# A change to a kernel

A Trainium2 kernel in raw Bass. Each change is traced through the code before it is run; then its result is given, and at the end why.

## The inputs

From the reference program:

~~~python
D_MODEL = 1024
BATCH = 1
SEQ = 128
DEPTH = 1
DEC_BATCH = 1
DEC_SEQ = 1024
PAST_LEN = 128
GRID_W = 64
NH = 4
DK = 128
DV = 256
D_A = NH * DV
CHUNK = 64
POOL_WINDOWS = (2, 4, 8, 16)
POOL_GROUP = 128
D_POOL = POOL_GROUP * len(POOL_WINDOWS)
D_FF = 2816
CONV_W = 3
EPS = 1e-6
IN_SIZES = (NH * DK, NH * DK, D_A, D_A, 2 * NH, 2 * NH, D_POOL, D_MODEL, D_MODEL)
IN_COLS = int(sum(IN_SIZES))
IN_SPLIT_POINTS = [int(s) for s in np.cumsum(IN_SIZES)[:-1]]
kernel_name = 'bidir_mlstm_pool_hybrid_diffusion_step'
_drawn_inputs = setup_inputs
def setup_inputs(seed: int = 0) -> dict:
    key = jax.random.key(seed)
    ks = jax.random.split(key, 32)
    nrm = lambda kk, shape, s: jax.random.normal(kk, shape, jnp.float32) * s
    gain = lambda kk, shape: 1.0 + 0.05 * jax.random.normal(kk, shape, jnp.float32)
    b_i = -1.0 + 0.1 * jax.random.normal(ks[10], (DEPTH, 2 * NH), jnp.float32)
    b_f = jnp.linspace(3.0, 6.0, 2 * NH, dtype=jnp.float32)[None, :] + 0.1 * jax.random.normal(ks[11], (DEPTH, 2 * NH), jnp.float32)
    return {
        'x_prompt': nrm(ks[0], (BATCH, SEQ, D_MODEL), 1.0),
        'x_sample': nrm(ks[1], (DEC_BATCH, DEC_SEQ, D_MODEL), 1.0),
        'state_C': nrm(ks[2], (DEC_BATCH, DEPTH, 2, NH, DK, DV), DK ** -0.5),
        'state_n': nrm(ks[3], (DEC_BATCH, DEPTH, 2, NH, DK), DK ** -0.5),
        'state_m': nrm(ks[4], (DEC_BATCH, DEPTH, 2, NH), 0.5),
        'c': nrm(ks[5], (DEC_BATCH, D_MODEL), 1.0),
        'c_ctx': nrm(ks[6], (D_MODEL,), 1.0),
        'w_ada': nrm(ks[7], (DEPTH, D_MODEL, 6 * D_MODEL), 0.5 * D_MODEL ** -0.5),
        'b_ada': nrm(ks[8], (DEPTH, 6 * D_MODEL), 0.02),
        'g_pre_mix': gain(ks[9], (DEPTH, D_MODEL)),
        'g_post_mix': gain(ks[12], (DEPTH, D_MODEL)),
        'g_pre_ffn': gain(ks[13], (DEPTH, D_MODEL)),
        'g_post_ffn': gain(ks[14], (DEPTH, D_MODEL)),
        'w_in': nrm(ks[15], (DEPTH, D_MODEL, IN_COLS), D_MODEL ** -0.5),
        'b_gates': jnp.concatenate([b_i, b_f], axis=-1),
        'g_head': gain(ks[16], (DEPTH, NH, DV)),
        'w_pool': nrm(ks[17], (DEPTH, len(POOL_WINDOWS), POOL_GROUP, POOL_GROUP), POOL_GROUP ** -0.5),
        'pool_scale': 1.0 + 0.1 * jax.random.normal(ks[18], (DEPTH, D_POOL), jnp.float32),
        'w_br_a': nrm(ks[19], (DEPTH, D_A, D_MODEL), D_A ** -0.5),
        'w_br_b': nrm(ks[20], (DEPTH, D_POOL, D_MODEL), D_POOL ** -0.5),
        'w_out': nrm(ks[21], (DEPTH, D_MODEL, D_MODEL), D_MODEL ** -0.5),
        'w_up': nrm(ks[22], (DEPTH, D_MODEL, 2 * D_FF), D_MODEL ** -0.5),
        'conv_w': nrm(ks[23], (DEPTH, CONV_W, 2 * D_FF), CONV_W ** -0.5),
        'conv_b': nrm(ks[24], (DEPTH, 2 * D_FF), 0.02),
        'w_down': nrm(ks[25], (DEPTH, D_FF, D_MODEL), D_FF ** -0.5),
    }
def setup_inputs(seed=0):
    import zlib
    import numpy as np
    out = dict(_drawn_inputs(seed))
    spreads = {}
    factors = {'state_C': 8.0,
     'state_n': 8.0,
     'state_m': 8.0,
     'g_post_mix': 3.6,
     'g_pre_ffn': 2.813,
     'g_post_ffn': 3.944,
     'g_head': 6.949,
     'conv_b': 7.567,
     'pool_scale': 2.842}
    for name, (base, spread) in spreads.items():
        noise = np.random.default_rng([zlib.crc32(name.encode()), seed]).standard_normal(out[name].shape)
        drawn = base * np.exp(spread * noise) if base else spread * noise
        out[name] = __import__('jax').numpy.asarray(drawn.astype(out[name].dtype))
    for name, factor in factors.items():
        out[name] = (out[name] * factor).astype(out[name].dtype)
    return out
~~~

## The kernel

This version passes the check below. Parts that the changes do not touch are left out, as marked.

~~~python
import numpy as np
import concourse.bass as bass
from concourse import mybir
F32 = mybir.dt.float32
F32R = mybir.dt.float32r
BF16 = mybir.dt.bfloat16
ALU = mybir.AluOpType
ACT = mybir.ActivationFunctionType
P = 128
DM = 1024
KD = DM // P
CTX = 128
LAT = 1024
T = CTX + LAT
NT = T // P
# ... lines 16 to 18 left out
NH = 4
DK = 128
DV = 256
VW = DV + 1
VP = DV + 2
# ... lines 24 to 53 left out
        at = H_POOL + g * (ROW + CTX)
# ... lines 55 to 60 left out
def plan():
    rest = [("o", j) for j in range(8)] + [("ga", j) for j in range(8)] + [("gb", j) for j in range(8)]
    mains = [("gates", 0), ("q", 0), ("v", 0), ("v", 1)] + [("u", g) for g in range(4)]
    mains += [("k", 0)]
    seg_start = len(mains)
# ... lines 66 to 72 stand in the diff
        mains += seg
    return mains, seg_start
def build(nc, x_prompt, x_sample, state_C, state_n, state_m, c, c_ctx, w_ada, b_ada, g_pre_mix, g_post_mix,
          g_pre_ffn, g_post_ffn, w_in, b_gates, g_head, w_pool, pool_scale, w_br_a, w_br_b, w_out, w_up,
          conv_w, conv_b, w_down, consts, y_prompt, y_sample, new_C, new_n, new_m):
    mains, SEG = plan()
    NM = len(mains)
    POOL_SPLIT = {SEG + NT * (NH - 1) + 5 + n: groups for n, groups in enumerate(((0,), (1,), (2, 3)))}
    NORM_AT = {SEG + NT * (h + 1) + 1: h for h in range(NH - 1)}
    NORM_AT[NM - 1] = NH - 1
    RS = 3
    LS = 5
    GSLOTS = 3
    SEEN = (NT - 1) // 2
    HALF = SEEN + 1
# ... lines 88 to 95 left out
    S_BR = NM
# ... lines 97 to 117 left out
    def pool_steps(m):
        groups = [mains[m - 2][1]] if m >= 2 and mains[m - 2][0] == "u" and m < SEG else []
# ... lines 120 to 156 left out
    def unit_done_q(s):
        return main_q(s, NB - 1) + 1
    def values_q(h):
        return unit_done_q(mains.index(("v", 2 * h + 1)))
    base = [(nc.sbuf_base + 63) // 64 * 64]
    def place(name, shape, dt=F32, at=None):
        size = int(np.prod(shape[1:])) * (2 if dt == BF16 else 4)
        off = base[0] if at is None else at
        if at is None:
            base[0] += (size + 31) // 32 * 32
        return nc.alloc_sbuf_tensor_at(name, shape, dt, offset=off)
# ... lines 168 to 177 left out
    HH0 = base[0]
# ... lines 179 to 181 left out
    ring_lo = place("ring_lo", [P, RS, 1024], F32R)
    raw = place("raw", [P, RS, 1024])
    R = base[0]
# ... lines 185 to 191 stand in the diff
            kT[i] = kT[0]
            VT0 = base[0]
            base[0] += 4 * T
        vaug[i] = place(f"vaug{i}", [P, NT, VW])
        if i == 0:
            SC0 = base[0]
            work = [place(f"work{j}", [P, T]) for j in range(2)]
        HM1 = base[0]
        hm[i] = place(f"hm{i}", [P, NT, DV])
    stage = [place(f"stage{i}", [P, T]) for i in range(2)]
    base_of_gates = base[0]
    kw_lo = place("kw_lo", [P, 2, P], F32R)
# ... lines 204 to 223 stand in the diff
    coef_rows = place("coef_rows", [32, P], at=base[0] - 1024)
    ones = place("ones", [P, 1])
    ones_pair = place("ones_pair", [P, 2], F32R)
    mask = place("mask", [P, 2, P], BF16)
    assert base[0] <= nc.sbuf_usable_end, (base[0], nc.sbuf_usable_end)
# ... lines 229 to 253 left out
    pT_hi = place("pT_hi", [P, 4, T], F32R, at=R)
    pF = place("pF", [P, 4, T], at=SC0)
    pT_lo = place("pT_lo", [P, 4, T], F32R, at=SC0)
# ... lines 257 to 320 left out
    ps = nc.alloc_psum_tensor("ps", [P, 8, 512], F32)
# ... lines 322 to 337 left out
    S = nc.alloc_semaphore
# ... lines 339 to 346 left out
    done0, evac0 = S("done0"), S("evac0")
# ... lines 348 to 350 left out
    act_seq, dve_seq, pool_seq = S("act_seq"), S("dve_seq"), S("pool_seq")
# ... lines 352 to 357 left out
    att_scores, att_cached, att_exps, att_weights = S("att_scores"), S("att_cached"), S("att_exps"), S("att_weights")
    att_values, att_outputs, att_state = S("att_values"), S("att_outputs"), S("att_state")
    state_in, new_state_stored, new_m_stored = S("state_in"), S("new_state_stored"), S("new_m_stored")
    head_squares, head_roots, hscaled = S("head_squares"), S("head_roots"), S("hscaled")
    stored, head_stored = [S("stored0"), S("stored1")], [S("head_stored0"), S("head_stored1")]
    pooled_in, pooled_hi_done, pooled_lo_done = S("pooled_in"), S("pooled_hi_done"), S("pooled_lo_done")
# ... lines 364 to 480 left out
        elif p in (3, 4) and n % NC % 2 == p - 3:
            combine_no["f", n % NC + 6 * NC] = len(combine_no) + 1
    done_at, at = {}, NT
# ... lines 484 to 491 left out
    summed_at, c22_at, at = {}, {}, NT
# ... lines 493 to 528 left out
    def evac_main(act, q0, dst, scale, after_first, last=0):
        for b in range(NB):
            act.wait_ge(done0, q0 + b + 1)
            act.activation(dst[:, b * BW:(b + 1) * BW], ps[:, b, 0:BW], ACT.Copy, scale=scale).then_inc(evac0, 1)
            if b == last:
                after_first()
    def free_slot(eng, s):
        if s < RS or s in (RU + 1, RU + 2):
            return
        if s - RS < S_BR:
            eng.wait_ge(done0, unit_done_q(s - RS + (s - RS < NM and mains[s - RS][0] == "v" and mains[s - RS][1] % 2 == 0)))
# ... lines 540 to 549 left out
    def quarter_tiles(eng, done, k, before, lo=0, hi=8):
# ... lines 551 to 563 left out
    with nc.Block() as block:
        @block.sync
        def _(sp):
# ... lines 567 to 594 left out
            def gates_load(x):
# ... lines 596 to 598 left out
                if x >= GSLOTS:
                    sp.wait_ge(att_state, 2 * (x - GSLOTS + 1))
                h, i = x // NT, x % NT
                for d, cx in enumerate(step_tiles(i)):
                    sp.dma_start(GE[:, x % GSLOTS, d, :, :], z_gates[d, h, cx].partition_broadcast(P)).then_inc(gates_in[x % GSLOTS], 16)
# ... lines 604 to 764 left out
            sp.wait_ge(new_state_stored, 16 * 4 * NH)
            sp.wait_ge(new_m_stored, 32)
        @block.gpsimd
        def _(pool):
# ... lines 769 to 790 left out
            for h in range(NH):
                if h:
                    pool.wait_ge(att_outputs, 18 * h)
                for d in range(2):
                    pool.dma_start(Cst[:, d, 0:DV], state_C[0, 0, d, h]).then_inc(state_in, 16)
                    pool.dma_start(Cst[:, d, DV:VW], state_n[0, 0, d, h].rearrange("(r c) -> r c", c=1)).then_inc(state_in, 16)
                pool.wait_ge(att_state, 18 * h + 2)
                for d in range(2):
                    pool.dma_start(new_C[0, 0, d, h], Cctx[:, d, 0:DV]).then_inc(new_state_stored, 16)
                    pool.dma_start(new_n[0, 0, d, h].rearrange("(r c) -> r c", c=1), Cctx[:, d, DV:VW]).then_inc(new_state_stored, 16)
                if h:
                    pool.wait_ge(evac0, values_q(min(h + 1, NH - 1)))
# ... lines 803 to 811 left out
                if h == NH - 1:
                    pool.wait_ge(evac0, 3 * use_of[("hm", 2 * (NH - 2) + 1)] + 3)
                    for g in range(4):
                        pool.wait_ge(*store_of[("pool", g)])
                        pool.dma_start(pF[:, g, :], Z["pool"][g]).then_inc(pooled_in, 16)
            for w, (what, d) in enumerate(loads):
                if w == 0:
                    pool.wait_ge(att_state, 2 * (NT * NH - 1))
                if w == 1:
                    pool.wait_ge(mod_rows_stored, 16 * ROWS)
                    pool.dma_start(mod_rows[:, :], z_mod.rearrange("a (c p) -> (a c) p", p=P)).then_inc(mod_rows_in, 16)
                    pool.wait_ge(att_outputs, 2 * NT * NH)
                    pool.wait_ge(att_state, 2 * NT * NH)
                    pool.wait_ge(new_state_stored, 16 * 4 * NH)
                pool.wait_ge(*store_of[(what, d)])
                if w >= LS:
                    last, e = loads[w - LS]
                    if last == "gb":
                        pool.wait_ge(evac1, NB * (e + 1))
                    elif last in ("o", "hm"):
                        pool.wait_ge(tile_used, HEAD_ORDER.index(e) + 1)
# ... lines 833 to 897 left out
        def _(pe):
            def take0(q):
                if q >= 3:
                    pe.wait_ge(evac0, q - 2)
# ... lines 902 to 1011 left out
            for b in range(NB):
                q = 3 * use_of["gates"] + b
                take0(q)
                pe.wait_ge(evac0, RQ * (b + 1))
                for j in range(TB):
                    mm = pe.transpose(ps[:, b, j * P:(j + 1) * P], gate_tok[:, b * TB + j, :], ident[:, :])
                mm.then_inc(done0, 1)
# ... lines 1019 to 1026 stand in the diff
                        pe.wait_ge(att_weights, NT * (h - 1) + HALF)
                        pe.wait_ge(att_cached, SEEN * h)
                if i >= 1:
                    pe.wait_ge(att_weights, NT * h + i)
                if i >= 2:
                    pe.wait_ge(att_cached, SEEN * h + i - 1)
                for d, cx in enumerate(step_tiles(i)):
                    if i or d == 0:
                        tok = slice(cx * P, (cx + 1) * P)
                        pe.matmul(ps[:, bank, d * P:(d + 1) * P], kT[v][:, tok], qT[v][:, tok], start=True, stop=True)
                        mm = pe.transpose(ps[:, bank, (2 + d) * P:(3 + d) * P], kT[v][:, tok], ident[:, :])
                mm.then_inc(att_scores, 1)
            def attention_values(h, i, d):
# ... lines 1040 to 1042 left out
                pe.wait_ge(att_weights, e + 1)
                if i == 0 and d == 0:
                    pe.wait_ge(evac0, values_q(h))
                if i == 1 and d == 0:
                    pe.wait_ge(state_in, 64 * (h + 1))
                if e and d == 0:
                    pe.wait_ge(att_outputs, 2 * e)
                    pe.wait_ge(att_state, 2 * e)
                n = d if i else 0
# ... lines 1052 to 1059 stand in the diff
                    mm = pe.matmul(ps[:, KV_BANK[d], 0:VP], kw_lo[:, d, :], v_hi[:, n, :], start=False, stop=True)
                mm.then_inc(att_values, 1)
            def value_product(m, half, b):
                r = (m - half) % RS
                assert r + 1 < RS
                for j, t in enumerate(VALUE_TILES[half][b]):
                    out = ps[:, b, j * DV:(j + 1) * DV].rearrange("p (a b) -> p a b", b=P)
# ... lines 1067 to 1083 left out
            for m, (kind, idx) in enumerate(mains):
                seg = m - SEG
                if m in TURN_AT:
                    hm_turn(*TURN_AT[m])
# ... lines 1088 to 1094 stand in the diff
                    ada_sum(ADA0)
                pe.wait_ge(lo_ready, m + 2 if kind == "v" and idx % 2 == 0 else m + 1)
                for b in range(NB):
                    take0(q0 + b)
                    if b == 2 and m > RU and m in ADA_AT:
                        pe.wait_ge(evac0, q0 + 1)
                    if kind == "v":
                        value_product(m, idx % 2, b).then_inc(done0, 1)
                    else:
                        block_product(ps[:, b, 0:BW], m, b, KD, H_hi, H_lo).then_inc(done0, 1)
# ... lines 1105 to 1110 stand in the diff
                    if m < NM - 1:
                        attention_values(seg // NT, seg % NT, 0)
                    attention_values(seg // NT, seg % NT, 1)
# ... lines 1114 to 1122 left out
                if m == SEG - 3:
# ... lines 1124 to 1129 left out
            for d in range(KD):
                s = S_BR + d
                if d == 0:
                    pe.wait_ge(pooled_lo_done, 4)
                    pe.wait_ge(att_weights, NT * NH)
                pe.wait_ge(lo_ready, s + 1)
                for b in range(NB):
                    if b == NB - 1 and d == 0:
                        pe.wait_ge(att_outputs, 2 * NT * NH)
                    if d:
                        pe.wait_ge(evac1, 3 * (d - 1) + b + 1)
                    block_product(ps[:, 3 + b, 0:BW], s, b, 4, pT_hi, pT_lo).then_inc(done1, 1)
# ... lines 1142 to 1245 left out
            def down_tile(n, t):
                p, j = down_cell(n)
                d = n % DR
                if j == 0:
# ... lines 1250 to 1255 left out
                    elif p == 2:
                        pe.wait_ge(first_copied, TILE_ORDER.index(t) + 1)
# ... lines 1258 to 1301 left out
            def first_up(half, b):
                bank, done = ((0, done0), (3, done1))[half]
                r = (S_FF + half) % RS
                if b == 0:
                    pe.wait_ge(lo_ready, S_FF + half + 1)
                    pe.wait_ge(evac2, NT) if half else pe.wait_ge(evac0, Q_FF)
# ... lines 1308 to 1330 left out
        def _(act):
            seq = [0]
            def link(ins):
                seq[0] += 1
                ins.then_inc(act_seq, 1)
                act.wait_ge(act_seq, seq[0])
            def hi_split(s):
# ... lines 1338 to 1343 left out
                act.activation(split_of(s)[0][:, 0:w], raw[:, n % RS, 0:w], ACT.Copy).then_inc(hi_ready, 1)
            def ff_hi(j):
# ... lines 1346 to 1354 left out
                act.activation(ring_hi[:, r, :], raw[:, n0 % RS, :], ACT.Copy).then_inc(hi_ready, 1)
# ... lines 1356 to 1369 left out
            def row_copy(n):
                act.wait_ge(row_done, n + 1)
                act.activation(ada_row[:, n, :], ps[0:2, ROW_BANK[n], :], ACT.Copy).then_inc(row_read, 1)
# ... lines 1373 to 1376 left out
            act.activation(vT[:, :], ps[:, 7, 0:NV], ACT.Copy).then_inc(vec_done, 1)
# ... lines 1378 to 1396 left out
            def query_evac(b):
                act.wait_ge(done0, RQ * b + 1)
                act.activation(qT[0][:, b * BW:(b + 1) * BW], ps[:, RQ * b % 3, 0:BW], ACT.Copy, scale=QSCALE).then_inc(evac0, 1)
            def value_evac(t):
# ... lines 1401 to 1405 left out
                act.activation(gate_tok[:, t, :].rearrange("p (g c) -> p g c", c=32)[:, :, 0:4],
                               ps[:, q % 3, DV:DV + 16].rearrange("p (g c) -> p g c", c=4), ACT.Copy).then_inc(evac0, 1)
            def gate_evac(b):
# ... lines 1409 to 1413 left out
                act.activation(Gt[1][0:GR, tok], ps[64:64 + GR, b, 0:BW], ACT.Identity, bias=gbias[0:GR, 1:2]).then_inc(evac0, 1)
            def value_hi(j):
                n = raw_n(2 + j)
                act.wait_ge(landed[n % RS], 16 * (n // RS + 1))
                act.activation(value_part(j, "hi"), value_part(j, "raw"), ACT.Copy).then_inc(hi_ready, 1)
# ... lines 1419 to 1446 left out
            act.wait_ge(evac0, 3 * use_of["gates"] + NB)
# ... lines 1448 to 1455 left out
            def put(item, q_end):
                w = stage_no[item]
                act.wait_ge(evac0, q_end)
                act.dma_start(Z[item[0]][item[1]], stage[w % 2][:, :]).then_inc(stored[w % 2], 16)
            def evac_copy(q0, dst, scale=None, func=ACT.Copy):
                for b in range(NB):
# ... lines 1462 to 1467 left out
                    act.activation(out, src, func, **kw_).then_inc(evac0, 1)
# ... lines 1469 to 1477 left out
            def value_rounding(h, i):
                v = h % 2
                if h == 0 and i == 0:
                    act.wait_ge(g_rows_stored, 32)
                    act.activation(v_hi[:, :, DV:VP], vaug[0][:, 0:2, DV:VW].to_broadcast([P, 2, VP - DV]), ACT.Copy)
                else:
                    act.wait_ge(att_values, 2 * (h * NT + i))
                if i == 0:
                    act.wait_ge(evac0, values_q(h))
                    act.activation(v_hi[:, 0, 0:DV], vaug[v][:, 0, 0:DV], ACT.Copy).then_inc(v_rounded, 1)
                else:
                    for d, cx in enumerate(step_tiles(i)):
                        ins = act.activation(v_hi[:, d, 0:DV], vaug[v][:, cx, 0:DV], ACT.Copy)
                    ins.then_inc(v_rounded, 1)
            def hm_norm(h):
                act.wait_ge(att_outputs, 18 * (h + 1))
                for t in range(NT):
                    if t:
                        act.wait_ge(head_squares, NT * h + t)
                    out = ps[:, 7, 0:DV] if h == NH - 1 else SC[:, SEEN - 1, 0:2, :].rearrange("p a b -> p (a b)")
# ... lines 1498 to 1502 left out
            for m, (kind, idx) in enumerate(mains):
                seg = m - SEG
# ... lines 1505 to 1526 left out
                if m == SEG - 2:
                    act.wait_ge(gate_rows_ready, 1)
                    link(act.activation(Gt[7][0:GR, :], Gt[7][0:GR, :], ACT.Exp))
                    for d in range(2):
                        act.dma_start(z_gates[d, :, :, 1, :], gate_row_tiles(7, d)).then_inc(e_rows_stored, 16)
                def exps():
                    e = seg + 1
                    if m > RU and m in ADA_AT:
                        act.wait_ge(evac0, q0 + 1)
                        act.dma_start(z_mod[rows_by(m) - 1:rows_by(m), :], mod_row[:, :]).then_inc(mod_rows_stored, 16)
                    if 0 <= e < NT * NH:
                        act.wait_ge(gate_args, e + 1)
                        w = GE[:, e % GSLOTS, :, 0, :]
                        act.activation(w, w, ACT.Exp).then_inc(att_exps, 1)
# ... lines 1541 to 1546 stand in the diff
                elif kind == "u":
                    act.wait_ge(group_pooled, max(idx, 1))
                    for b in range(NB):
                        act.wait_ge(done0, q0 + b + 1)
                        lo = b * BW
                        if b == 0:
                            act.activation(padded[idx % 2][:, CTX_AT:CTX_AT + CTX], ps[:, b, 0:CTX], ACT.Copy)
                            lo = CTX
                        r0, nr = (lo - CTX) // ROW, ((b + 1) * BW - lo) // ROW
                        act.activation(latent_rows(padded[idx % 2], LAT_AT)[:, r0:r0 + nr, :],
                                       ps[:, b, lo - b * BW:BW].rearrange("p (r c) -> p r c", c=ROW), ACT.Copy).then_inc(evac0, 1)
                elif kind == "v":
# ... lines 1559 to 1562 left out
                    for b, own in enumerate(VALUE_TILES[idx % 2]):
                        act.wait_ge(done0, q0 + b + 1)
                        act.activation(vaug[idx // 2 % 2][:, own[0]:own[-1] + 1, 0:DV],
                                       ps[:, b, 0:len(own) * DV].rearrange("p (t c) -> p t c", c=DV), ACT.Copy).then_inc(evac0, 1)
# ... lines 1567 to 1574 left out
                if seg >= 0 and 1 <= seg % NT < HALF:
                    act.wait_ge(att_weights, seg + 1)
                    parts = 2 if seg % NT == 1 else 4
                    act.activation(SC[:, seg % NT - 1, 0:parts, :], ps[:, 3, 0:parts * P].rearrange("p (a b) -> p a b", b=P),
                                   ACT.Copy).then_inc(att_cached, 1)
# ... lines 1580 to 1587 left out
                if m == SEG - 1:
                    exps()
                if m == SEG - 3:
                    act.wait_ge(gate_cols_done, 1)
                    for src, dst, f, sc_ in ((3, a_tok, ACT.Copy, 1.0), (4, en_tok, ACT.Exp, -1.0)):
                        for d in range(2):
                            ins = act.activation(dst[:, :, d, :], ps[:, src, 0:NT * GR].rearrange("p (t r) -> p t r", r=GR)
                                                 [:, :, 32 * d:32 * d + NH], f, scale=sc_)
                    ins.then_inc(gate_cols_ready, 1)
                for g in POOL_SPLIT.get(m, ()):
                    act.wait_ge(pooled_in, 64)
                    act.activation(pT_hi[:, g, :], pF[:, g, :], ACT.Copy).then_inc(pooled_hi_done, 1)
                if m == NM - 1:
                    sig("gb", 0)
                if m in NORM_AT:
                    hm_norm(NORM_AT[m])
                    if m == NM - 1:
                        hm_roots(NORM_AT[m])
            for d in range(KD):
# ... lines 1607 to 1616 left out
                act.activation(H_hi[:, k, :], tiles[:, w % LS, :], ACT.Copy).then_inc(head_hi_done, 1)
# ... lines 1618 to 1629 left out
            for b in range(NB):
# ... lines 1631 to 1634 left out
                for k in range(KD):
                    act.activation(H_hi[:, k, tok], mixF[:, k, tok], ACT.Copy).then_inc(mix_hi_done, 1)
# ... lines 1637 to 1661 left out
            def up_hi_split(s, i):
# ... lines 1663 to 1682 left out
                act.activation(up_hi[i][:, :], src, ACT.Copy).then_inc(up_hi_done, 1)
# ... lines 1684 to 1713 left out
            def hold(s):
# ... lines 1715 to 1717 left out
                act.activation(split_half(held["g1"][:, :]), pair_bank(SLOT_BANK[7 * s % 4]), ACT.Copy).then_inc(product_held, 1)
# ... lines 1719 to 1803 left out
            def first_copies():
                for n, t in enumerate(TILE_ORDER):
                    act.wait_ge(done2, done_at[0, t])
                    act.activation(c12[:, t, :], ps[:, SET[0][t], :], ACT.Copy).then_inc(first_copied, 1)
                act.wait_ge(done2, done_at[0, "c"])
                act.activation(c0[0][:, :], ps[:, SET[1][0], :], ACT.Copy).then_inc(first_copied, 1)
# ... lines 1810 to 1823 left out
                    sum_squares("rest", t, half_tile(t, 1 if t < 5 else 0), stat)
            def root(t):
                act.wait_ge(final_means, mean_of["rest", t])
# ... lines 1827 to 1852 left out
        def _(dve):
            seq = [0]
            def link(ins):
                seq[0] += 1
                ins.then_inc(dve_seq, 1)
                dve.wait_ge(dve_seq, seq[0])
            def sub_hi(out, full, hi):
                return dve.tensor_tensor(out, full, hi.bitcast(F32), ALU.subtract)
            def lo_split(s):
# ... lines 1862 to 1868 left out
                sub_hi(lo[:, 0:w], raw[:, n % RS, 0:w], hi[:, 0:w]).then_inc(lo_ready, 1)
            def ff_lo(j):
                n0, r = N_FF + j, (S_FF + j) % RS
                dve.wait_ge(hi_ready, S_FF + j)
                sub_hi(ring_lo[:, r, :], raw[:, n0 % RS, :], ring_hi[:, r, :]).then_inc(lo_ready, 1)
# ... lines 1874 to 1880 left out
            sub_hi(gate_lo, wgate[:, :, :], gate_hi).then_inc(lo_ready, 1)
            def first_coef(half):
# ... lines 1883 to 1885 left out
                for at in (lo, KD + lo):
                    ins = dve.tensor_tensor(modT[:, at:at + 4, :], pairs(2 * at), rows(V_BADA + at, 4), ALU.add)
# ... lines 1888 to 1919 left out
            def norm_split(n0, tile, slots, b, ks=range(KD), direct=True):
                for k in ks:
# ... lines 1922 to 1926 left out
                    sub_hi(H_lo[:, k, tok], tile[:, w % slots, :], H_hi[:, k, tok]).then_inc(h_split_done, 1)
            def value_lo(j):
                dve.wait_ge(hi_ready, 2 + j)
                sub_hi(value_part(j, "lo"), value_part(j, "raw"), value_part(j, "hi")).then_inc(lo_ready, 1)
# ... lines 1931 to 1971 left out
            def gate_arguments(e):
                h, i = e // NT, e % NT
                dve.wait_ge(gates_in[e % GSLOTS], 32 * (e // GSLOTS + 1))
                for d, cx in enumerate(step_tiles(i)):
                    row = GE[:, e % GSLOTS, d, 0, :]
                    ins = dve.scalar_tensor_tensor(out=row, in0=row, scalar=a_tok[:, cx, d, h:h + 1], in1=mask[:, d, :],
                                                   op0=ALU.add, op1=ALU.add)
                ins.then_inc(gate_args, 1)
            def attention_weights(h, i):
                e = h * NT + i
                v, bank = h % 2, 3
                W, E = GE[:, e % GSLOTS, :, 0, :], GE[:, e % GSLOTS, :, 1, :]
                dve.wait_ge(att_exps, e + 1)
                if i < HALF:
                    dve.wait_ge(att_scores, HALF * h + i + 1)
                    part = lambda n: ps[:, bank, n * P:(n + 1) * P]
                else:
                    dve.wait_ge(att_cached, SEEN * (h + 1))
                    part = lambda n: SC[:, NT - 1 - i, n, :]
                if 1 <= i < HALF:
                    dve.tensor_tensor(Pt[:, :, :], ps[:, bank, 0:2 * P].rearrange("p (a b) -> p a b", b=P), W, ALU.mult)
                else:
                    for d in range(2):
                        dve.tensor_tensor(Pt[:, d, :], part(0 if i == 0 else 1 - d), W[:, d, :], ALU.mult)
# ... lines 1996 to 2001 stand in the diff
                    link(dve.tensor_scalar(kw_hi[:, d, :], part(n), W[:, d, last:last + 1], None, ALU.mult))
                    dve.scalar_tensor_tensor(out=kw_lo[:, d, :], in0=part(n), scalar=W[:, d, last:last + 1],
                                             in1=kw_hi[:, d, :].bitcast(F32), op0=ALU.mult, op1=ALU.subtract)
                if i == NT - 1:
                    link(ins)
                link(dve.tensor_copy(Pt_hi[:, :, :], Pt[:, :, :]))
                sub_hi(Pt_lo[:, :, :], Pt[:, :, :], Pt_hi[:, :, :])
                dve.wait_ge(v_rounded, e + 1)
                if i == 0:
                    ins = sub_hi(v_lo[:, 0, :], vaug[v][:, 0, 0:DV], v_hi[:, 0, 0:DV])
                else:
                    for d, cx in enumerate(step_tiles(i)):
                        ins = sub_hi(v_lo[:, d, :], vaug[v][:, cx, 0:DV], v_hi[:, d, 0:DV])
                ins.then_inc(att_weights, 1)
            def attention_outputs(h, i, d):
# ... lines 2017 to 2019 left out
                last = (1 - d) * (P - 1)
                dve.wait_ge(att_values, 2 * e + d + 1)
                if i == 0:
                    if h:
# ... lines 2024 to 2030 stand in the diff
                                                 op0=ALU.mult, op1=ALU.max)
                if i == NT - 1:
                    lower.then_inc(att_state, 1)
                    dve.wait_ge(att_state, 2 * e + d + 1)
                else:
                    link(lower)
                link(dve.tensor_tensor(den, ps[:, 5 + d, DV:VW], den, ALU.max))
                link(dve.reciprocal(rec, den))
                if (i == 0 and d == 0) or 1 <= i <= 4:
                    dve.tensor_scalar(hd[:, cx, :], ps[:, 5 + d, 0:DV], rec, None, ALU.mult).then_inc(att_outputs, 1)
                else:
                    dve.scalar_tensor_tensor(out=hd[:, cx, :], in0=ps[:, 5 + d, 0:DV], scalar=rec, in1=hd[:, cx, :],
                                             op0=ALU.mult, op1=ALU.add).then_inc(att_outputs, 1)
            def ada_products(a):
# ... lines 2045 to 2047 left out
                for k in range(KD):
                    w = raw[:, n % RS, k * P:(k + 1) * P]
                    for cond in range(2):
# ... lines 2051 to 2054 left out
                        else:
                            dve.wait_ge(ada_mac, done - 1)
                            ins = dve.scalar_tensor_tensor(out=part, in0=w, scalar=condT[:, cond, k:k + 1], in1=part,
                                                           op0=ALU.mult, op1=ALU.add)
                        if k == KD - 1 and cond:
                            if a == ADA0:
                                ins.then_inc(ada_summed, 1)
                            else:
                                link(ins)
                                if a > ADA0 + 1:
                                    dve.wait_ge(mod_rows_stored, 16 * (a - ADA0 - 1))
                                link(dve.tensor_copy(part_hi[:, :, :], ada_part[:, :, :]))
                                sub_hi(part_lo[:, :, :], ada_part[:, :, :], part_hi[:, :, :]).then_inc(ada_summed, 1)
                        else:
                            ins.then_inc(ada_mac, 1)
            def head_turned(h, j):
                item = ("hm", 2 * h + j)
                st = stage[stage_no[item] % 2]
                dve.wait_ge(o_sigmoid, item[1] + 1)
                dve.wait_ge(evac0, 3 * use_of[item] + 3)
                dve.scalar_tensor_tensor(out=st[:, :], in0=st[:, :], scalar=vT[:, V_GH + item[1]:V_GH + item[1] + 1],
                                         in1=work[j][:, :], op0=ALU.mult, op1=ALU.mult).then_inc(head_staged, 1)
            def gate_branch_b(d):
                if d == 4:
                    dve.wait_ge(evac0, Q_P1)
                wb = load_of[("gb", d)] % LS
                dve.wait_ge(sigmoids_done, sigmoids.index(("gb", d)) + 1)
# ... lines 2082 to 2085 left out
            def head_scale(h):
                dve.wait_ge(head_squares, NT * (h + 1))
                dve.tensor_scalar(hstat[:, 0, :], hstat[:, 0, :], 1.0 / DV, EPS, ALU.mult, ALU.add).then_inc(head_roots, 1)
# ... lines 2089 to 2093 left out
            def pool_group(g):
# ... lines 2095 to 2100 left out
                dve.wait_ge(evac0, 3 * use_of[("main", mains.index(("u", g)))] + 3)
# ... lines 2102 to 2115 left out
            for m, (kind, idx) in enumerate(mains):
                seg = m - SEG
                if m < RU:
                    continue
                if mains[m - 1][0] == "u":
                    pool_group(mains[m - 1][1])
                if RU < m < SEG:
                    lo_split(m + 2)
                if m == SEG - 1:
# ... lines 2125 to 2130 stand in the diff
                    gate_arguments(0)
                    ada_products(ADA_AT[SEG])
                if seg >= 0:
                    h, i = seg // NT, seg % NT
                    if seg + 1 < NT * NH:
                        gate_arguments(seg + 1)
                    attention_weights(h, i)
                    if m in TURN_AT:
                        head_turned(*TURN_AT[m])
                    if not (kind == "v" and idx % 2):
                        lo_split(m + 2)
                    if m + 1 in ADA_AT:
                        ada_products(ADA_AT[m + 1])
                    if m - 1 in NORM_AT:
                        head_scale(NORM_AT[m - 1])
                    attention_outputs(h, i, 0)
                    attention_outputs(h, i, 1)
                if kind == "v" and idx % 2:
                    lo_split(m + 2)
                if seg >= 0:
                    for g in POOL_SPLIT.get(m, ()):
                        dve.wait_ge(pooled_hi_done, g + 1)
                        sub_hi(pT_lo[:, g, :], pF[:, g, :], pT_hi[:, g, :]).then_inc(pooled_lo_done, 1)
                    if m == NM - 1:
                        gate_branch_b(0)
                        head_scale(NORM_AT[m])
            def second_coef():
                dve.wait_ge(rows_turned, 2)
                at = ADA0 + 1
                link(dve.tensor_tensor(modT[:, at:48, :], ps[:, 6, P:P + 2 * ROWS].rearrange("p (a c) -> p a c", c=2),
# ... lines 2161 to 2163 left out
                for n, (mod, gain) in enumerate(((16, V_GQM), (40, V_GQF))):
                    ins = dve.tensor_tensor(coefG[:, n, :, :].rearrange("p c k -> p k c"), modT[:, mod:mod + KD, :],
                                            rows(gain, KD), ALU.mult)
                ins.then_inc(coef2, 1)
            for d in range(KD):
# ... lines 2169 to 2172 left out
                if k >= HG:
                    dve.wait_ge(evac0, 3 * use_of[("hm", k)] + 3)
                    dve.wait_ge(sigmoids_done, sigmoids.index(("o", k)) + 1)
# ... lines 2176 to 2183 left out
                sub_hi(H_lo[:, k, :], tiles[:, wh % LS, :], H_hi[:, k, :]).then_inc(tile_used, 1)
            gate_branch_b(KD - 1)
            lo_split(S_BR + KD + 1)
            for d in range(KD):
# ... lines 2188 to 2190 left out
                dve.wait_ge(sigmoids_done, sigmoids.index(("ga", d)) + 1)
                for b in range(NB):
# ... lines 2193 to 2195 left out
                    dve.tensor_tensor(tiles[:, wa, tok], ps[:, b, 0:BW], tiles[:, wa, tok], ALU.mult).then_inc(evac0, 1)
                    dve.wait_ge(evac0, q)
                    ins = dve.tensor_tensor(mixF[:, d, tok], tiles[:, wa, tok], mixF[:, d, tok], ALU.add)
# ... lines 2199 to 2275 left out
            def up_lo_split(s, i):
# ... lines 2277 to 2282 left out
                sub_hi(up_lo[i][:, :], src, up_hi[i][:, :]).then_inc(up_lo_done, 1)
# ... lines 2284 to 2291 left out
            def outer_taps(s, n, what, half_f, half_t):
                dve.wait_ge(tap_started, 4 * s + n)
                parts = HALF_ROWS[half_t]
                for shift in (-1, 1):
                    for lo, nr, ln in parts:
# ... lines 2297 to 2301 left out
                        ins = dve.scalar_tensor_tensor(out=out, in0=src, scalar=vcol(w + NF * half_f + PLAIN + s), in1=out,
# ... lines 2303 to 2398 left out
            def product_sums(p, tiles=TILE_ORDER, part=0):
# ... lines 2400 to 2403 left out
                for t in tiles:
                    dve.wait_ge(done2, done_at[p, t])
                    q = ps[:, SET[p % 2][t], :]
                    if p == 1:
                        dve.wait_ge(first_copied, TILE_ORDER.index(t) + 1)
# ... lines 2409 to 2419 left out
                    for out, x, op in steps:
                        ins = dve.tensor_tensor(out[:, t, :], x[:, t, :], q, op)
# ... lines 2422 to 2425 left out
            def mean(t):
                dve.wait_ge(final_roots, stat_of["rest", t])
# ... lines 2428 to 2511 left out
~~~

## The check

Each version is built for the chip and then run in the instruction-level simulator with its race detector on. The run must end, and the outputs must be finite and agree with the reference within bounds. A version can fail by a data race, a semaphore race, a deadlock, NaN or inf, wrong values, a read of memory that it has not written, or a refusal by the build. The simulator fills memory that was never written with NaN and refuses most reads of bytes that still belong to an earlier tile.

## Change 1, to the kernel above

~~~diff
--- before.py
+++ after.py
@@ -66,7 +66,7 @@
     for h in range(NH):
         seg = []
         if h + 1 < NH:
-            seg += [("v", 2 * h + 2), ("v", 2 * h + 3), ("q", h + 1)] + rest[:4] + [("k", h + 1)] + rest[4:5]
+            seg += [("v", 2 * h + 2), ("v", 2 * h + 3)] + rest[:5] + [("k", h + 1), ("q", h + 1)]
             rest = rest[5:]
         else:
             seg += rest
@@ -185,7 +185,12 @@
     qT, kT, vaug, hm = [None, None], [None, None], [None, None], [None, None]
     for i in range(2):
         base_of_head1 = base[0]
-        qT[i] = place(f"qT{i}", [P, T])
+        if i == 0:
+            qT[i] = place("qT", [P, T])
+        else:
+            qT[i] = qT[0]
+            QT0 = base[0]
+            base[0] += 4 * T
         if i == 0:
             kT[i] = place("kT", [P, T])
         else:
@@ -204,20 +209,24 @@
     GE = place("GE", [P, GSLOTS, 2, 2, P])
     Pt_hi = place("Pt_hi", [P, 2, P], F32R)
     v_hi = place("v_hi", [P, 2, VP], F32R, at=VT0)
-    v_lo = place("v_lo", [P, 2, DV], F32R, at=VT0 + (8 * VP + 31) // 32 * 32)
+    Cst_lo = place("Cst_lo", [P, 2, VP], F32R, at=VT0 + (8 * VP + 31) // 32 * 32)
+    v_lo = place("v_lo", [P, 2, DV], F32R, at=QT0)
+    part_hi = place("part_hi", [P, 2, P], F32R, at=QT0 + 8 * DV)
+    mod_row = place("mod_row", [1, 2 * P], at=QT0 + 8 * DV)
     a_tok = place("a_tok", [P, NT, 2, NH])
     en_tok = place("en_tok", [P, NT, 2, NH])
     ST0 = base[0]
-    Cst = place("Cst", [P, 2, VW])
+    Cst = place("Cst", [P, 2, VP])
     Cctx = place("Cctx", [P, 2, VW])
+    Cst_hi = place("Cst_hi", [P, 2, VP], F32R, at=base[0] - 2080)
     AT0 = base[0]
     Pt = place("Pt", [P, 2, P])
     Pt_lo = place("Pt_lo", [P, 2, P], F32R, at=AT0)
     kw_hi = place("kw_hi", [P, 2, P], F32R)
     qs = place("qs", [P, 2, P])
+    qs_lo = place("qs_lo", [P, 2, P], F32R, at=base[0] - 1024)
     SC = place("SC", [P, SEEN, 4, P])
-    part_hi = place("part_hi", [P, 2, P], F32R, at=base[0] - 2048 * SEEN + 1024)
-    mod_row = place("mod_row", [1, 2 * P], at=base[0] - 2048 * SEEN + 1024)
+    qs_hi = place("qs_hi", [P, 2, P], F32R, at=base[0] - 2048 * SEEN + 1024)
     ada_part = place("ada_part", [P, 2, P])
     part_lo = place("part_lo", [P, 2, P], F32R, at=base[0] - 1024)
     mod_rows = place("mod_rows", [2 * ROWS, P], at=base[0] - 512)
@@ -1019,8 +1028,8 @@
             def attention_scores(h, i):
                 v, bank = h % 2, 3
                 if i == 0:
-                    mk = mains.index(("k", h))
-                    pe.wait_ge(evac0, unit_done_q(mk))
+                    last = max(mains.index(("k", h)), mains.index(("q", h)))
+                    pe.wait_ge(evac0, unit_done_q(last))
                     if h == 0:
                         pe.wait_ge(gate_cols_ready, 1)
                     else:
@@ -1052,8 +1061,12 @@
                 pe.matmul(ps[:, 5 + d, 0:VP], Pt_hi[:, d, :], v_hi[:, n, :], start=True, stop=False)
                 pe.matmul(ps[:, 5 + d, 0:DV], Pt_hi[:, d, :], v_lo[:, n, :], start=False, stop=False)
                 pe.matmul(ps[:, 5 + d, 0:VP], Pt_lo[:, d, :], v_hi[:, n, :], start=False, stop=(i == 0))
-                if i:
-                    mm = pe.matmul(ps[:, 5 + d, 0:VW], qs[:, d, :], Cst[:, d, :], start=False, stop=True)
+                if i == 1:
+                    mm = pe.matmul(ps[:, 5 + d, 0:VW], qs[:, d, :], Cst[:, d, 0:VW], start=False, stop=True)
+                elif i:
+                    pe.matmul(ps[:, 5 + d, 0:VP], qs_hi[:, d, :], Cst_hi[:, d, :], start=False, stop=False)
+                    pe.matmul(ps[:, 5 + d, 0:VP], qs_hi[:, d, :], Cst_lo[:, d, :], start=False, stop=False)
+                    mm = pe.matmul(ps[:, 5 + d, 0:VP], qs_lo[:, d, :], Cst_hi[:, d, :], start=False, stop=True)
                 if i < NT - 1:
                     pe.matmul(ps[:, KV_BANK[d], 0:VP], kw_hi[:, d, :], v_hi[:, n, :], start=True, stop=False)
                     pe.matmul(ps[:, KV_BANK[d], 0:DV], kw_hi[:, d, :], v_lo[:, n, :], start=False, stop=False)
@@ -1088,7 +1101,7 @@
                 q0 = 3 * use_of[("main", m)]
                 if m < RU:
                     continue
-                if seg >= 0 and seg % NT < HALF:
+                if seg >= 0 and seg % NT < HALF and (seg % NT or seg == 0):
                     attention_scores(seg // NT, seg % NT)
                 take0(q0)
                 if m == RU:
@@ -1105,6 +1118,8 @@
                     if b == 0 and m > RU and m in ADA_AT:
                         take0(q0 + 2)
                         ada_sum(ADA_AT[m])
+                    if seg > 0 and seg % NT == 0 and b == 0:
+                        attention_scores(seg // NT, 0)
                     if m == NM - 1 and b == 1:
                         attention_values(NH - 1, NT - 1, 0)
                 if seg >= 0:
@@ -1541,6 +1556,8 @@
                     if m - 1 in NORM_AT:
                         hm_roots(NORM_AT[m - 1])
                 if kind == "q":
+                    if seg >= 0:
+                        act.wait_ge(att_weights, seg + 1)
                     evac_main(act, q0, qT[idx % 2], QSCALE, exps)
                 elif kind == "k":
                     evac_main(act, q0, kT[idx % 2], 1.0, (lambda: None) if m == SEG - 1 else exps)
@@ -1996,6 +2013,15 @@
                 if i:
                     for d, cx in enumerate(step_tiles(i)):
                         ins = dve.tensor_tensor(qs[:, d, :], qT[v][:, cx * P:(cx + 1) * P], E[:, d, :], ALU.mult)
+                if i > 1:
+                    link(ins)
+                    if i == 2:
+                        dve.wait_ge(new_state_stored, 64 * (h + 1))
+                    dve.wait_ge(att_state, 2 * e)
+                    dve.tensor_copy(Cst_hi[:, :, :], Cst[:, :, :])
+                    link(dve.tensor_copy(qs_hi[:, :, :], qs[:, :, :]))
+                    sub_hi(Cst_lo[:, :, :], Cst[:, :, :], Cst_hi[:, :, :])
+                    ins = sub_hi(qs_lo[:, :, :], qs[:, :, :], qs_hi[:, :, :])
                 for d in range(2 if i < NT - 1 else 0):
                     last = (1 - d) * (P - 1)
                     n = 2 if i == 0 else 2 + d if i < HALF else 3 - d
@@ -2024,7 +2050,7 @@
                         dve.wait_ge(new_state_stored, 64 * h)
                     dve.tensor_copy(Cctx[:, d, :], ps[:, KV_BANK[d], 0:VW]).then_inc(att_state, 1)
                 elif i < NT - 1:
-                    dve.scalar_tensor_tensor(out=Cst[:, d, :], in0=Cst[:, d, :], scalar=GE[:, e % GSLOTS, d, 1, last:last + 1],
+                    dve.scalar_tensor_tensor(out=Cst[:, d, 0:VW], in0=Cst[:, d, 0:VW], scalar=GE[:, e % GSLOTS, d, 1, last:last + 1],
                                              in1=ps[:, KV_BANK[d], 0:VW], op0=ALU.mult, op1=ALU.add).then_inc(att_state, 1)
                 den, rec = den_rec[:, 2 * d:2 * d + 1], den_rec[:, 2 * d + 1:2 * d + 2]
                 lower = dve.scalar_tensor_tensor(out=den, in0=ps[:, 5 + d, DV:VW], scalar=-1.0, in1=en_tok[:, cx, d, h:h + 1],
@@ -2125,6 +2151,7 @@
                     dve.wait_ge(gate_cols_ready, 1)
                     dve.wait_ge(new_m_stored, 32)
                     dve.wait_ge(e_rows_stored, 32)
+                    dve.memset(Cst[:, :, VW:VP], 0.0)
                     dve.memset(vaug[0][:, :, DV:VW], 1.0)
                     dve.memset(vaug[1][:, :, DV:VW], 1.0)
                 if seg == -1:
~~~

### Trace

1. Hunks in order.
 - Plan: heads 0 to 2 now end with `("k", h + 1), ("q", h + 1)`, so q is unit 8 of 9.
 - `qT[1]` becomes `qT[0]`, and its old 4608 bytes become the QT0 region.
 - `Cst_lo` takes v_lo's place after v_hi. `v_lo`, `part_hi` and `mod_row` move to QT0. `Cst` widens to VP, `Cst_hi` lies on Cctx, `qs_lo` lies on qs, and `qs_hi` lies in SC.
 - Scores wait for the later of k and q.
 - For i > 1, banks 5+d get three F32R products instead of one fp32 product.
 - Scores of step 0 of heads 1 to 3 move behind block 0 of the main unit.
 - The q evacuation waits on `att_weights`.
 - DVE splits Cst and qs. The Cst update is sliced to VW, and the pad column is memset.

2. Space inside the overlays. v_hi takes 2·258·4 = 2064 bytes, rounded to 2080, and Cst_lo takes 2064 more: 4144 of 4608. At QT0, v_lo is 2048 and part_hi 1024: 3072 of 4608. Cst is 2064, in the 2080 that 2056 already rounded to, so no growth. Cst_hi (2064) at `base[0] - 2080` is exactly Cctx's slot. qs_hi at `base[0] - 2048 * SEEN + 1024` is SC[:, 0, 2:4]. The cache copy for i = 1 uses `parts = 2`, so slot 0 never holds parts 2 and 3. The fit is good everywhere.

3. Is Cst_hi written while Cctx is still being stored? At i == 2 DVE has `dve.wait_ge(new_state_stored, 64 * (h + 1))`; four stores of 16 per head make 64. The pool queue issues them after `att_state` reaches 18h+2, set at i = 0, and the Cst loads just ahead on that queue are already needed by PE at i = 1. There is no cycle. For the next head, DVE rewrites Cctx at i = 0 only after `att_values` 2e+d+1, behind the matmuls of the old Cst_hi. PE matmuls complete in program order, as the Trainium skill's TensorE page states, so that overlay holds.

4. Does the split read finished data? `link(ins)` waits for the last qs write, `att_state` 2e covers both Cst updates of step e-1 (DVE issues outputs(e-1) before weights(e)), and `link(dve.tensor_copy(qs_hi...))` follows the Cst_hi copy on DVE's strict FIFO. sub_hi into qs_lo works in place, element on element. The pad column is defined by `dve.memset(Cst[:, :, VW:VP], 0.0)` at SEG-1, and the loads write only 0:VW. The operands of the three products are F32R pairs; the moving ones and the output have width 258, and the output is in one bank. This is legal.

5. Is qT overwritten by the next q while the old head reads it? For head 1 the q unit is seg 8. ACT waits `att_weights` 9, which DVE raises after the i = 8 qs reads, so the old reads are closed off. DVE's weights(8) needs att_exps 9, raised in seg 7, and v_rounded 9. The call site of value_rounding is in lines left out, so whether it comes before this evacuation cannot be shown. The next head's scores wait `unit_done_q(last)` with last = q, after block 0 of the next unit. That block's bank needs only evacuations of the q unit that do not depend on those scores.

6. Who else owns qT's bytes? `R = base[0]` is followed at once by the loop, so `place("qT", ...)` lies at R, kT at R+4608, and vaug0 at R+9216. The kept line is `pT_hi = place("pT_hi", [P, 4, T], F32R, at=R)`, 4608 bytes per group. Thus pT_hi[:, 0] is qT, pT_hi[:, 1] is kT, and groups 2 and 3 fall on vaug0. Before, head 3 (v = 1) read qT[1], outside this span. Now qT[1] is the tensor at R.

7. When is group 0 written? `POOL_SPLIT` has keys SEG + 9·3 + 5 + n, so seg 32 has group 0, seg 33 has group 1 and seg 34 has groups 2 and 3. At seg 32, which is head 3 step 5, ACT runs `act.activation(pT_hi[:, g, :], pF[:, g, :], ACT.Copy)` with g = 0, after pooled_in 64. That overwrites all 1152 columns of qT.

8. Is qT still wanted afterwards? `qT[v][:, cx * P:(cx + 1) * P]` is read for every i ≥ 1, including i = 6, 7, 8 at segs 33 to 35. At the end of seg 32 DVE runs `dve.wait_ge(pooled_hi_done, g + 1)` for g = 0, so its reads at seg 33 certainly come after the overwrite. On a chip, those steps would multiply pooled activations, rather than queries, by the gate row E. qs_hi and qs_lo would then be products of pooled data, and the state term added into banks 5 and 6 would be wrong for both directions. The values stay finite. kT is safe: its last score reads are at i = 4, seg 31.

9. Is there also a race at seg 32? DVE's weights(3, 5) reads qT in that segment while ACT writes it. ACT's exps waits gate_args 34, which DVE raises before weights(32), so that gives no order. A value_rounding(33) ahead of the pool split would wait att_values 66 and order them, but its place is left out. The race is possible and not established by printed lines.

10. Remaining places. part_hi and mod_row share bytes as before, guarded by the printed mod_rows_stored wait. The first-step product still uses fp32 qs and `Cst[:, d, 0:VW]`. Whether earlier buffers use base_of_head1 is in lines left out.

11. Weighing. The certain fault is pT_hi group 0 landing on the now shared qT during head 3. On a chip, steps 6 to 8 of that head would lose their queries in both directions on every schedule, and the result would flow into y_sample. Gains such as g_head (scaled by 6.949) do not hide it. The seg 32 overlap could be reported first as a race, and a hidden call order could give a hang, but neither is shown. The forecast is wrong values.

Verdict before the run: it gives wrong values (chance of passing: 6 in 100).

### Result

The version failed with a data race.

~~~text
RaceCondition: Single-core race (core 0)
WRITE(pT_hi_130) without proper synchronization with prior op READ(qT_64) which is DVE instruction #1595, but this WRITE is only synchronized with DVE instructions through #1591.
Prior Instruction I-19463 : DVE TensorTensor out=[dt.float32@qs_90_set+128:[[256, 128], [1, 128]]] in=[dt.float32@qT_64_set+512:[[1152, 128], [1, 128]], dt.float32@GE_75_set+1408:[[1536, 128], [1, 128]]] op=AluOpType.mult  update:S[dve_seq]++1
Current Instruction I-14700 : ACT Activation wait:S[pooled_in]>=64 out=[dt.float32r@pT_hi_130_set:[[4608, 128], [1, 1152]]] in=[dt.float32@pF_131_set:[[4608, 128], [1, 1152]], 0, 1, 0] func=ActivationFunctionType.Copy  update:S[pooled_hi_done]++1
~~~

## Trying a fix

Step 9 names this race, on the overlay of steps 6 to 8: ACT I-14700 writes pT_hi_130 group 0 over qT_64, still read by DVE #1595, ordered only through #1591. Group 0 must be split last, after all 36 `att_weights`; the other groups can keep their segments.

~~~diff
--- before.py
+++ after.py
@@ -78,5 +78,5 @@
     mains, SEG = plan()
     NM = len(mains)
-    POOL_SPLIT = {SEG + NT * (NH - 1) + 5 + n: groups for n, groups in enumerate(((0,), (1,), (2, 3)))}
+    POOL_SPLIT = {SEG + NT * (NH - 1) + 6 + n: groups for n, groups in enumerate(((1,), (2, 3), (0,)))}
     NORM_AT = {SEG + NT * (h + 1) + 1: h for h in range(NH - 1)}
     NORM_AT[NM - 1] = NH - 1
@@ -1614,4 +1614,6 @@
                 for g in POOL_SPLIT.get(m, ()):
                     act.wait_ge(pooled_in, 64)
+                    if g == 0:
+                        act.wait_ge(att_weights, NT * NH)
                     act.activation(pT_hi[:, g, :], pF[:, g, :], ACT.Copy).then_inc(pooled_hi_done, 1)
                 if m == NM - 1:
@@ -2177,5 +2179,5 @@
                 if seg >= 0:
                     for g in POOL_SPLIT.get(m, ()):
-                        dve.wait_ge(pooled_hi_done, g + 1)
+                        dve.wait_ge(pooled_hi_done, g or 4)
                         sub_hi(pT_lo[:, g, :], pF[:, g, :], pT_hi[:, g, :]).then_inc(pooled_lo_done, 1)
                     if m == NM - 1:
~~~

Group 0 now lands at seg 35, after the last qT read, which precedes `att_weights` 36. Groups 1, 2, 3, 0 raise `pooled_hi_done` to 1, 2, 3, 4, matching `g or 4`, and `pooled_lo_done` still ends at 4. No bytes move. The new ACT wait should not close a cycle, since PE needs the same count before its last block. The remaining risk is a hidden overlay on QT0 in left-out lines, or a left-out user of these counts. Chance of passing: 77 in 100.

The patched version passed the check.

The run confirms that the order closes the reported pair, and the check found nothing else in the patched version; it was not run on a chip. This is a cure: `att_weights` 36 is raised later in the same step as the last qT reads, and all overlays of the change stay. Group 0 gives up its earlier split, at seg 32, and with it that overlap with steps 6 to 8 of head 3. No run tested a hunk alone.

## Why change 1 failed

The rule, from the code's layout and the message: a write over shared bytes must be ordered after every read of what they held before. Before the change head 3 read a separate `qT[1]`, outside the span of pT_hi, so a split of group 0 at seg 32 needed no order against head 3's reads; `qT[i] = qT[0]` removed that protection. The results on a chip would be wrong too, by step 8: DVE waits for the overwrite at seg 32 and then reads qT again at segs 33 to 35. The race at seg 32 is also no matter of the simulator alone: the Trainium skill's architecture page calls unsynchronised concurrent access to the same memory a real hazard.

The trace in hindsight. Steps 6 to 8 found the overlap, and step 9 named the very pair that was reported, but called the race only possible. Step 11 then ranked wrong values first, leaving open that some unprinted call might order seg 32. No printed wait gives that order: directly before the copy the printed lines show only `act.wait_ge(pooled_in, 64)`, and the printed exps wait, `gate_args` 34, is met before the qs products. Lines left out could have held such a wait; the message settles that none orders the pair. With the race detector on, such a pair stops the run before any comparison of outputs.

On a chip, the wrong values of step 8 are a real second fault, but no run shows them. The patched version is free of them, because group 0 waits for all 36 weight steps. Step 11's remark that g_head does not hide the error was not computed.

To carry over. When two buffers are merged into one, list every later tensor placed over the surviving address, and check that each of its writes to the shared bytes is ordered, by program order on one engine where that is enough or by a chain of waits or explicit drains, after the last read of those bytes by the user that moved in. If the printed waits give no such order, rank the race ahead of wrong values from the same overlap.
